# Layer-0 start-up: the conditioning vector, its broadcast, and the first shift and scale modulation columns moved further onto the tensor engine

A Trainium2 kernel in Tile, reviewed for correctness before it was run.

## The reference

~~~python
import jax
import jax.numpy as jnp
from jax import lax
import numpy as np
D_MODEL = 1024
BATCH = 1
SEQ = 512
DEPTH = 2
GRID_W = 64
CTX_LEN = 256
EPS = 1e-6
N_MOD = 6
HEAD_DIM = 64
N_Q_HEADS = D_MODEL // 128
N_KV_HEADS = N_Q_HEADS // 4
Q_GROUP = N_Q_HEADS // N_KV_HEADS
Q_W = N_Q_HEADS * HEAD_DIM
KV_W = N_KV_HEADS * HEAD_DIM
Q_BLOCK = 128
ROPE_THETA = 10000.0
ROPE_AXIS_DIM = HEAD_DIM // 2
ROPE_FREQS = ROPE_AXIS_DIM // 2
GMLP_CHUNK = 128
GMLP_GROUPS = 4
GMLP_WIDTH = D_MODEL // 2
GMLP_GROUP_W = GMLP_WIDTH // GMLP_GROUPS
GLA_HEADS = 4
GLA_QK_W = D_MODEL // 4
GLA_V_W = D_MODEL // 2
GLA_DK = GLA_QK_W // GLA_HEADS
GLA_DV = GLA_V_W // GLA_HEADS
GLA_RANK = 16
GLA_TAU = 16.0
GLA_CHUNK = 64
FFN_HIDDEN = 128 * ((8 * D_MODEL // 3 + 127) // 128)
CONV_WIDTH = 3
IN_SPLITS = (GMLP_WIDTH, GMLP_WIDTH, Q_W, KV_W, KV_W, GLA_QK_W, GLA_QK_W, GLA_V_W, GLA_RANK, GLA_RANK, GLA_V_W, D_MODEL, D_MODEL, D_MODEL)
IN_WIDTH = sum(IN_SPLITS)
kernel_name = "hybrid_gated_branch_diffusion_block"
def rms_norm(x, g):
    xf = x.astype(jnp.float32)
    y = xf * lax.rsqrt(jnp.mean(xf * xf, axis=-1, keepdims=True) + EPS)
    return (y * g.astype(jnp.float32)).astype(x.dtype)
def adaln(cond, w, b):
    m = jax.nn.silu(cond) @ w + b
    return m.reshape(cond.shape[0], 1, N_MOD, D_MODEL)
def modulate(h, shift, scale):
    return h * (1 + scale) + shift
def split_in(p):
    out, start = [], 0
    for w in IN_SPLITS:
        out.append(p[..., start:start + w])
        start += w
    return out
def to_heads(p, n_heads, dim):
    return p.reshape(p.shape[0], p.shape[1], n_heads, dim)
def axial_rope_tables(n_tokens, dtype):
    rows = n_tokens // GRID_W
    t_row = jnp.repeat(jnp.arange(rows, dtype=jnp.int32), GRID_W)
    t_col = jnp.tile(jnp.arange(GRID_W, dtype=jnp.int32), rows)
    inv_freq = ROPE_THETA ** (-jnp.arange(ROPE_FREQS, dtype=jnp.float32) / ROPE_FREQS)
    ang_r = t_row.astype(jnp.float32)[:, None] * inv_freq
    ang_c = t_col.astype(jnp.float32)[:, None] * inv_freq
    return (jnp.cos(ang_r).astype(dtype)[:, None, :], jnp.sin(ang_r).astype(dtype)[:, None, :],
            jnp.cos(ang_c).astype(dtype)[:, None, :], jnp.sin(ang_c).astype(dtype)[:, None, :])
def rope_half(x, cos, sin):
    x1, x2 = x[..., :ROPE_FREQS], x[..., ROPE_FREQS:]
    return jnp.concatenate([x1 * cos - x2 * sin, x1 * sin + x2 * cos], axis=-1)
def apply_axial_rope(x, tables):
    cr, sr, cc, sc = tables
    return jnp.concatenate([rope_half(x[..., :ROPE_AXIS_DIM], cr, sr),
                            rope_half(x[..., ROPE_AXIS_DIM:], cc, sc)], axis=-1)
def block_attention(q, k, v):
    b, t = q.shape[0], q.shape[1]
    nb = t // Q_BLOCK
    qb = q.reshape(b, nb, Q_BLOCK, N_KV_HEADS, Q_GROUP, HEAD_DIM).transpose(1, 0, 2, 3, 4, 5)
    scale = HEAD_DIM ** -0.5
    def one_block(qi):
        s = jnp.einsum('bqhgd,bkhd->bhgqk', qi, k).astype(jnp.float32) * scale
        p = jax.nn.softmax(s, axis=-1).astype(v.dtype)
        return jnp.einsum('bhgqk,bkhd->bqhgd', p, v)
    o = lax.map(one_block, qb)
    return o.transpose(1, 0, 2, 3, 4, 5).reshape(b, t, Q_W)
def chunk_gmlp(u, v, norm_g, w_s, b_s):
    b, t, _ = u.shape
    n = t // GMLP_CHUNK
    u = jax.nn.gelu(u)
    v = rms_norm(jax.nn.gelu(v).reshape(b, n, GMLP_CHUNK, GMLP_GROUPS, GMLP_GROUP_W),
                 norm_g.reshape(GMLP_GROUPS, GMLP_GROUP_W))
    f = jnp.einsum('gij,bnjgc->bnigc', w_s, v) + b_s.T[:, :, None]
    return u * f.reshape(b, t, GMLP_WIDTH)
def gla_inputs(p_q, p_k, p_v, p_af, p_ab, w_a2, b_a):
    b, t, _ = p_q.shape
    q = to_heads(p_q, GLA_HEADS, GLA_DK) * (GLA_DK ** -0.5)
    k = to_heads(p_k, GLA_HEADS, GLA_DK)
    v = to_heads(p_v, GLA_HEADS, GLA_DV)
    def log_decay(a1, w2, b2):
        z = (a1 @ w2 + b2).astype(jnp.float32)
        return (jax.nn.log_sigmoid(z) / GLA_TAU).reshape(b, t, GLA_HEADS, GLA_DK)
    return q, k, v, log_decay(p_af, w_a2[0], b_a[0]), log_decay(p_ab, w_a2[1], b_a[1])
def gla_chunked(q, k, v, log_a, s0):
    b, t, h, dk = q.shape
    dv = v.shape[-1]
    n = t // GLA_CHUNK
    q = q.astype(jnp.float32).reshape(b, n, GLA_CHUNK, h, dk)
    k = k.astype(jnp.float32).reshape(b, n, GLA_CHUNK, h, dk)
    v = v.astype(jnp.float32).reshape(b, n, GLA_CHUNK, h, dv)
    cum = jnp.cumsum(log_a.astype(jnp.float32).reshape(b, n, GLA_CHUNK, h, dk), axis=2)
    cum_last = cum[:, :, -1:]
    q_in = q * jnp.exp(cum)
    k_in = k * jnp.exp(-cum)
    k_st = k * jnp.exp(cum_last - cum)
    mask = jnp.tril(jnp.ones((GLA_CHUNK, GLA_CHUNK), dtype=bool))
    att = jnp.where(mask, jnp.einsum('bnihd,bnjhd->bnhij', q_in, k_in), 0.0)
    o = jnp.einsum('bnhij,bnjhv->bnihv', att, v)
    u = jnp.einsum('bnjhd,bnjhv->nbhdv', k_st, v)
    decay = jnp.exp(cum_last[:, :, 0]).transpose(1, 0, 2, 3)
    def step(s, inp):
        d, u_n = inp
        return d[..., None] * s + u_n, s
    s_final, s_in = lax.scan(step, s0.astype(jnp.float32), (decay, u))
    o = o + jnp.einsum('bnihd,nbhdv->bnihv', q_in, s_in)
    return o.reshape(b, t, h, dv), s_final
def gla_chunked_reverse(q, k, v, log_a, s0):
    o, s = gla_chunked(q[:, ::-1], k[:, ::-1], v[:, ::-1], log_a[:, ::-1], s0)
    return o[:, ::-1], s
def gla_output(o, r, g):
    b, t = o.shape[0], o.shape[1]
    o = rms_norm(o, g.reshape(GLA_HEADS, GLA_DV)).reshape(b, t, GLA_V_W)
    return (o * jax.nn.silu(r.astype(jnp.float32))).astype(r.dtype)
def merge_branches(gate_logits, y_a, y_b, y_c, w_a, w_b, w_c, w_o):
    g_a, g_b, g_c = gate_logits
    merged = (jax.nn.sigmoid(g_a) * (y_a @ w_a) + jax.nn.sigmoid(g_b) * (y_b @ w_b)
              + jax.nn.sigmoid(g_c) * (y_c @ w_c))
    return merged @ w_o
def conv_ffn(h, w_up, cw, cb, w_down):
    t = h.shape[1]
    half = CONV_WIDTH // 2
    a = h @ w_up
    ap = jnp.pad(a, ((0, 0), (half, half), (0, 0)))
    a = cb + sum(ap[:, j:j + t] * cw[j] for j in range(CONV_WIDTH))
    g, val = jnp.split(a, 2, axis=-1)
    return (jax.nn.silu(g) * val) @ w_down
def setup_inputs(seed: int = 0) -> dict:
    key = jax.random.key(seed)
    ks = jax.random.split(key, 26)
    f32 = jnp.float32
    nrm = lambda k, shape, scale: jax.random.normal(k, shape, f32) * scale
    gain = lambda k, shape: 1.0 + 0.02 * jax.random.normal(k, shape, f32)
    F2 = 2 * FFN_HIDDEN
    return {
        'x': nrm(ks[0], (BATCH, SEQ, D_MODEL), 1.0),
        'c': nrm(ks[1], (BATCH, D_MODEL), 1.0),
        'ctx': nrm(ks[2], (BATCH, CTX_LEN, D_MODEL), 1.0),
        'c_ctx': nrm(ks[3], (D_MODEL,), 1.0),
        'w_ada': nrm(ks[4], (DEPTH, D_MODEL, N_MOD * D_MODEL), 0.5 * D_MODEL ** -0.5),
        'b_ada': nrm(ks[5], (DEPTH, N_MOD * D_MODEL), 0.02),
        'norm1_g': gain(ks[6], (DEPTH, D_MODEL)),
        'norm2_g': gain(ks[7], (DEPTH, D_MODEL)),
        'w_in': nrm(ks[8], (DEPTH, D_MODEL, IN_WIDTH), D_MODEL ** -0.5),
        'q_norm_g': gain(ks[9], (DEPTH, HEAD_DIM)),
        'k_norm_g': gain(ks[10], (DEPTH, HEAD_DIM)),
        'gmlp_norm_g': gain(ks[11], (DEPTH, GMLP_WIDTH)),
        'w_spatial': nrm(ks[12], (DEPTH, GMLP_GROUPS, GMLP_CHUNK, GMLP_CHUNK), 0.5 * GMLP_CHUNK ** -0.5),
        'b_spatial': gain(ks[13], (DEPTH, GMLP_GROUPS, GMLP_CHUNK)),
        'w_alpha2': nrm(ks[14], (DEPTH, 2, GLA_RANK, GLA_QK_W), GLA_RANK ** -0.5),
        'b_alpha': nrm(ks[15], (DEPTH, 2, GLA_QK_W), 0.02),
        'gla_norm_g': gain(ks[16], (DEPTH, GLA_V_W)),
        'w_br_a': nrm(ks[17], (DEPTH, GMLP_WIDTH, D_MODEL), GMLP_WIDTH ** -0.5),
        'w_br_b': nrm(ks[18], (DEPTH, Q_W, D_MODEL), Q_W ** -0.5),
        'w_br_c': nrm(ks[19], (DEPTH, GLA_V_W, D_MODEL), GLA_V_W ** -0.5),
        'w_out': nrm(ks[20], (DEPTH, D_MODEL, D_MODEL), D_MODEL ** -0.5),
        'w_ffn_up': nrm(ks[21], (DEPTH, D_MODEL, F2), D_MODEL ** -0.5),
        'conv_w': nrm(ks[22], (DEPTH, CONV_WIDTH, F2), CONV_WIDTH ** -0.5),
        'conv_b': nrm(ks[23], (DEPTH, F2), 0.02),
        'w_ffn_down': nrm(ks[24], (DEPTH, FFN_HIDDEN, D_MODEL), FFN_HIDDEN ** -0.5),
        'final_norm_g': gain(ks[25], (D_MODEL,)),
    }
def reference(x, c, ctx, c_ctx, w_ada, b_ada, norm1_g, norm2_g, w_in, q_norm_g, k_norm_g,
              gmlp_norm_g, w_spatial, b_spatial, w_alpha2, b_alpha, gla_norm_g, w_br_a, w_br_b,
              w_br_c, w_out, w_ffn_up, conv_w, conv_b, w_ffn_down, final_norm_g):
    rope_tab = axial_rope_tables(x.shape[1], x.dtype)
    xc = ctx
    for l in range(DEPTH):
        last = l == DEPTH - 1
        mod_x = adaln(c, w_ada[l], b_ada[l])
        mod_c = adaln(c_ctx[None], w_ada[l], b_ada[l])
        hx = modulate(rms_norm(x, norm1_g[l]), mod_x[:, :, 0], mod_x[:, :, 1])
        hc = modulate(rms_norm(xc, norm1_g[l]), mod_c[:, :, 0], mod_c[:, :, 1])
        px = split_in(hx @ w_in[l])
        pc = split_in(hc @ w_in[l])
        kc = rms_norm(to_heads(pc[3], N_KV_HEADS, HEAD_DIM), k_norm_g[l])
        vc = to_heads(pc[4], N_KV_HEADS, HEAD_DIM)
        qx = apply_axial_rope(rms_norm(to_heads(px[2], N_Q_HEADS, HEAD_DIM), q_norm_g[l]), rope_tab)
        kx = apply_axial_rope(rms_norm(to_heads(px[3], N_KV_HEADS, HEAD_DIM), k_norm_g[l]), rope_tab)
        vx = to_heads(px[4], N_KV_HEADS, HEAD_DIM)
        att_x = block_attention(qx, jnp.concatenate([kc, kx], axis=1), jnp.concatenate([vc, vx], axis=1))
        qgc, kgc, vgc, lfc, lbc = gla_inputs(*pc[5:10], w_alpha2[l], b_alpha[l])
        s0 = jnp.zeros((xc.shape[0], GLA_HEADS, GLA_DK, GLA_DV), jnp.float32)
        oc_f, sc_f = gla_chunked(qgc, kgc, vgc, lfc, s0)
        oc_b, sc_b = gla_chunked_reverse(qgc, kgc, vgc, lbc, s0)
        qgx, kgx, vgx, lfx, lbx = gla_inputs(*px[5:10], w_alpha2[l], b_alpha[l])
        ox_f, _ = gla_chunked(qgx, kgx, vgx, lfx, sc_f)
        ox_b, _ = gla_chunked_reverse(qgx, kgx, vgx, lbx, sc_b)
        gla_x = gla_output(ox_f + ox_b, px[10], gla_norm_g[l])
        gm_x = chunk_gmlp(px[0], px[1], gmlp_norm_g[l], w_spatial[l], b_spatial[l])
        mix_x = merge_branches(px[11:14], gm_x, att_x, gla_x, w_br_a[l], w_br_b[l], w_br_c[l], w_out[l])
        x_mid = x + mod_x[:, :, 2] * mix_x
        hx2 = modulate(rms_norm(x_mid, norm2_g[l]), mod_x[:, :, 3], mod_x[:, :, 4])
        x = x_mid + mod_x[:, :, 5] * conv_ffn(hx2, w_ffn_up[l], conv_w[l], conv_b[l], w_ffn_down[l])
        if not last:
            qc = rms_norm(to_heads(pc[2], N_Q_HEADS, HEAD_DIM), q_norm_g[l])
            att_c = block_attention(qc, kc, vc)
            gla_c = gla_output(oc_f + oc_b, pc[10], gla_norm_g[l])
            gm_c = chunk_gmlp(pc[0], pc[1], gmlp_norm_g[l], w_spatial[l], b_spatial[l])
            mix_c = merge_branches(pc[11:14], gm_c, att_c, gla_c, w_br_a[l], w_br_b[l], w_br_c[l], w_out[l])
            xc_mid = xc + mod_c[:, :, 2] * mix_c
            hc2 = modulate(rms_norm(xc_mid, norm2_g[l]), mod_c[:, :, 3], mod_c[:, :, 4])
            xc = xc_mid + mod_c[:, :, 5] * conv_ffn(hc2, w_ffn_up[l], conv_w[l], conv_b[l], w_ffn_down[l])
    return rms_norm(x, final_norm_g)
_drawn_inputs = setup_inputs
def setup_inputs(seed=0):
    import zlib
    import numpy as np
    out = dict(_drawn_inputs(seed))
    spreads = {}
    factors = {'ctx': 2.753,
     'norm1_g': 7.33,
     'norm2_g': 6.413,
     'q_norm_g': 8.0,
     'k_norm_g': 8.0,
     'gmlp_norm_g': 8.0,
     'b_spatial': 8.0,
     'b_alpha': 8.0,
     'gla_norm_g': 8.0,
     'conv_b': 6.905,
     'final_norm_g': 2.811}
    for name, (base, spread) in spreads.items():
        noise = np.random.default_rng([zlib.crc32(name.encode()), seed]).standard_normal(out[name].shape)
        drawn = base * np.exp(spread * noise) if base else spread * noise
        out[name] = jnp.asarray(drawn.astype(out[name].dtype))
    for name, factor in factors.items():
        out[name] = (out[name] * factor).astype(out[name].dtype)
    return out
~~~

## The kernel before

This version passed the check below.

Parts that the change does not touch are left out, as marked.

~~~python
import math
from contextlib import ExitStack
import numpy as np
import concourse.bass as bass
import concourse.tile as tile
from concourse import mybir
from concourse._compat import with_exitstack
F32 = mybir.dt.float32
F32R = mybir.dt.float32r
I32 = mybir.dt.int32
AF = mybir.ActivationFunctionType
ALU = mybir.AluOpType
PSUM = bass.MemoryType.PSUM
P = 128
D = 1024
KT = 8
TX = 512
TC = 256
TA = TX + TC
EPS = 1e-6
HID = 2816
NH = HID // P
GELU_C = 0.7978845608028654
GELU_A = 0.044715
RS2 = 0.7071067811865476
SWAP = [(i + 16) % 32 for i in range(32)]
C_N1, C_N2, C_BADA, C_QG, C_QGP, C_KG, C_KGP, C_GMG, C_BAL, C_GLG, C_CW, C_CB = (
    0, 8, 16, 64, 65, 66, 67, 68, 72, 76, 80, 80 + 132)
C_LAYER = 80 + 132 + 44
C_FNG = 2 * C_LAYER
C_EPS = C_FNG + 8
C_EPS4 = C_EPS + 1
NCV = C_EPS + 2
GLA_FILL = ((2, (2, 2, 3, 3, 2, 3, 5), (3, 1, 3, 4, 3, 5, 4)),
            (3, (3, 3, 3, 3, 3, 3, 3), (3, 3, 3, 2, 3, 4, 4)))
ATT_FILL = ((3, 6, 3.5, 2.0, 0.968), (3, 1, 4.5, 1.255, 0.972))
PIECE = ((2, 1), (2, 2))
ADA_DOWN = (2, 3)
WAITING = (2, 3)
WAITING_O = (0, 2)
FB_W = (416, 512, 256)
@with_exitstack
def hybrid_kernel(ctx: ExitStack, tc: tile.TileContext, A: dict, out: bass.AP):
    nc = tc.nc
    V, S, G, TE = nc.vector, nc.scalar, nc.gpsimd, nc.tensor
    cnt = [0]
    ph = ["init"]
    pace = [None, None]
    def opened(name, bufs=1, **kw):
        cm = tc.tile_pool(name=name, bufs=bufs, **kw)
# ... lines 51 to 53 left out
    def T(pl, shape, tag, dt=F32, bufs=None):
        cnt[0] += 1
        return pl.tile(shape, dt, tag=tag, name=f"{ph[0]}__{tag}_{cnt[0]}", **({} if bufs is None else {"bufs": bufs}))
    cp = ctx.enter_context(tc.tile_pool(name="const", bufs=1))
    wp = ctx.enter_context(tc.tile_pool(name="w", bufs=1))
    tp = ctx.enter_context(tc.tile_pool(name="tmp", bufs=1))
    hp = ctx.enter_context(tc.tile_pool(name="h", bufs=1))
    def tmp(w=TA, dt=F32):
        return T(tp, [P, w], "t", dt, bufs=4)
    def ftmp(w=TA, dt=F32):
        return T(tp, [P, w], "f", dt, bufs=2)
    ident = T(cp, [P, P], "ident")
    G.dma_start(out=ident, in_=A["ident"])
    cv = T(cp, [P, NCV], "cv")
    G.dma_start(out=cv, in_=A["cvec"])
    ones = T(cp, [P, 3, P], "ones")
    G.dma_start(out=ones, in_=A["ones"])
    mods = [T(cp, [P, 48, 2], f"mods{l}") for l in range(2)]
    amod = T(cp, [P, 8, 2], "amod")
    def wload(src, n=D):
        raw = T(wp, [P, D], "wr", bufs=4)
        nc.sync.dma_start(out=raw[:, :n], in_=src)
        return raw
    def ada_load(pl, src, nb):
        w = T(pl, [P, D], "wa", bufs=nb)
        nc.sync.dma_start(out=w, in_=src)
        return w
    def ada_tile(pl, cond, l, j, nb=2):
        w = ada_load(pl, A["w_ada"][l, j], nb)
        for i in range(2):
            junk = T(pl, [P, D], "junk", dt=mybir.dt.bfloat16, bufs=1)
            V.scalar_tensor_tensor(junk, w, 1.0, cond[:, i, :], ALU.mult, ALU.mult, accum_out=mods[l][:, j, i:i + 1])
    def ada(pl, cond, l, chunks, nb=2):
        for ch in chunks:
            for kt in range(KT):
                old, ph[0] = ph[0], f"ada{l}"
                with tc.issue_after(pace[0].ins):
                    ada_tile(pl, cond, l, ch * 8 + kt, nb)
                    if kt == KT - 1:
                        ada_bias(l, ch)
                ph[0] = old
                yield
    psb = ctx.enter_context(tc.tile_pool(name="psb", bufs=3, space=PSUM))
    psm = ctx.enter_context(tc.tile_pool(name="psm", bufs=2, space=PSUM))
    def pair_of_banks():
        t = T(psb, [P, 1024], "big")
        return [t[:, :512], t[:, 512:]]
    def bank():
        return [T(psm, [P, 512], "sm")]
    def mix(*parts):
        return [p_[0] for p_ in parts] + [p_[1] for p_ in parts if len(p_) > 1]
    def first_mod(k):
        raw = ada_load(condp, A["w_ada0"][k], 6)
        ps, = bank()
        for q in range(KT):
            TE.matmul(out=ps[0:2, 0:P], lhsT=condT[:, 0, q, :], rhs=raw[:, q * P:(q + 1) * P],
                      start=(q == 0), stop=(q == KT - 1))
        b = C_BADA
        m = mods[0]
        with ExitStack() if k == 0 else tc.issue_after(pace[0].ins):
            ada_tile(condp, cond, 0, 8 + k, 6)
        S.activation(m[:, 8 + k, :], m[:, 8 + k, :], AF.Identity, bias=cv[:, b + 8 + k:b + 9 + k])
        V.scalar_tensor_tensor(amod[:, k, :], m[:, 8 + k, :], 1.0, cv[:, C_N1 + k:C_N1 + k + 1].to_broadcast([P, 2]),
                               ALU.add, ALU.mult)
        shr = T(xin, [2, P], "shr", bufs=2)
        S.copy(out=shr, in_=ps[0:2, 0:P])
        yield
        TE.transpose(ps[:, 256:258], shr, ident[0:2, 0:2])
        S.activation(m[:, k, :], ps[:, 256:258], AF.Identity, bias=cv[:, b + k:b + k + 1])
        yield
    def ada_bias(l, ch):
        c0 = l * C_LAYER + C_BADA + ch * 8
        m = mods[l][:, ch * 8:ch * 8 + 8, :]
        V.tensor_tensor(out=m, in0=m, in1=cv[:, c0:c0 + 8].unsqueeze(2).to_broadcast([P, 8, 2]), op=ALU.add)
    def drain(gen, n=None):
        while n is None or n > 0:
            if next(gen, "end") == "end":
                return
            if n is not None:
                n -= 1
    def ranges(W):
        return [(0, 0, TX)] if W == TX else [(0, 0, TX), (1, TX, TA)]
    def colmm(ps, lhsT, rhs, W):
        for _, a, b in ranges(W):
            TE.matmul(out=ps[:, a:b], lhsT=lhsT, rhs=rhs[:, a:b], start=True, stop=True)
    def rstd_of(ps, n):
        y0 = tmp()
        S.activation(y0[:, :n], ps, AF.Abs_reciprocal_sqrt, bias=cv[:, C_EPS:C_EPS + 1])
        y2 = tmp()
        S.activation(y2[:, :n], y0[:, :n], AF.Square, scale=RS2)
        V.scalar_tensor_tensor(y2[:, :n], ps, EPS, y2[:, :n], ALU.add, ALU.mult)
        V.scalar_tensor_tensor(y0[:, :n], y2[:, :n], 1.5, y0[:, :n], ALU.subtract, ALU.mult, reverse0=True)
        return y0
    def acc_sq(ss, first, x):
        n = x.shape[-1]
        if first:
            S.activation(ss[:, :n], x, AF.Square)
        else:
            sq = tmp()
            S.activation(sq[:, :n], x, AF.Square)
            V.tensor_tensor(out=ss[:, :n], in0=ss[:, :n], in1=sq[:, :n], op=ALU.add)
    def norm_r(ss, n, ps=None, sq=None):
        ps = bank()[0] if ps is None else ps
        if sq is not None:
            TE.matmul(out=ps[:, :n], lhsT=ones[:, 0, :], rhs=ss[:, :n], start=True, stop=False)
            TE.matmul(out=ps[:, :n], lhsT=ones[:, 0, :], rhs=sq[:, :n], start=False, stop=True)
            return rstd_of(ps[:, :n], n)
        TE.matmul(out=ps[:, :n], lhsT=ones[:, 0, :], rhs=ss[:, :n], start=True, stop=True)
        return rstd_of(ps[:, :n], n)
    def htiles():
        return ([T(hp, [P, TA], "hh", F32R, bufs=8) for _ in range(KT)],
                [T(hp, [P, TA], "hl", F32R, bufs=8) for _ in range(KT)])
    def set_amod(l, gcol, scale_ch):
        c = l * C_LAYER + gcol
        V.scalar_tensor_tensor(amod, mods[l][:, scale_ch * 8:scale_ch * 8 + 8, :], 1.0,
                               cv[:, c:c + 8].unsqueeze(2).to_broadcast([P, 8, 2]), ALU.add, ALU.mult)
    def h_tile(l, x, k, rg, r, shift_ch, h):
        i, a, b = rg
# ... lines 172 to 175 left out
        V.scalar_tensor_tensor(t[:, :n], x[:, a:b], amod[:, k, i:i + 1], r[:, :n], ALU.mult, ALU.mult)
        S.activation(hi, t[:, :n], AF.Identity, bias=sh)
        return V.scalar_tensor_tensor(lo, t[:, :n], sh, hi.bitcast(F32), ALU.add, ALU.subtract)
    def split(hi, lo, src):
        S.copy(out=hi, in_=src)
        return V.tensor_tensor(out=lo, in0=src, in1=hi.bitcast(F32), op=ALU.subtract)
    def wsplit(raw, n):
        wh = T(wp, [P, 512], "wh", F32R, bufs=4)
        wl = T(wp, [P, 512], "wl", F32R, bufs=4)
        with tc.high_priority(8):
            pace[1] = split(wh[:, :n], wl[:, :n], raw)
        return wh, wl
    def wsplits(raw, K, keep=None):
        if keep is not None:
            hi, lo = [T(*keep[:3], F32R, bufs=keep[3])[:, :K * P] for _ in range(2)]
            cuts = [(a, min(a + 512, K * P)) for a in range(0, K * P, 512)]
            for a, b in cuts:
                split(hi[:, a:b], lo[:, a:b], raw[:, a:b])
            return [(hi[:, a:b], lo[:, a:b]) for a, b in cuts]
        return [wsplit(raw[:, k0 * P:min(k0 + 4, K) * P], min(4, K - k0) * P) for k0 in range(0, K, 4)]
    def mm3(ps, w, k, K, hi, lo, rg):
        c = (k % 4) * P
        a_h, a_l = w[k // 4][0][:, c:c + P], w[k // 4][1][:, c:c + P]
        f, e = (k == 0), (k == K - 1)
        for _, a, b in rg:
            TE.matmul(out=ps[:, a:b], lhsT=a_h, rhs=hi[k][:, a:b], start=f, stop=False)
            TE.matmul(out=ps[:, a:b], lhsT=a_h, rhs=lo[k][:, a:b], start=False, stop=False)
        for _, a, b in rg:
            TE.matmul(out=ps[:, a:b], lhsT=a_l, rhs=hi[k][:, a:b], start=False, stop=e)
    def mtile_g(psb, raw, K, hi, lo, rg, every=8):
        ps = T(psb, [P, 1024], "big")
        if isinstance(rg, int):
            rg = ranges(rg)
        w = wsplits(raw, K)
        for k in range(K):
            mm3(ps, w, k, K, hi, lo, rg)
            if k % every == every - 1 and k < K - 1:
                yield
        return ps
    def mtile(*a):
        g = mtile_g(*a)
        while True:
            try:
                next(g)
            except StopIteration as e:
                return e.value
    def gelu2(dst, ps, t):
        S.activation(t, ps, AF.Square)
        V.scalar_tensor_tensor(t, t, 1.0 / GELU_A, ps, ALU.add, ALU.mult)
        S.activation(t, t, AF.Tanh, scale=GELU_C * GELU_A)
        V.scalar_tensor_tensor(dst, t, 1.0, ps, ALU.add, ALU.mult)
    spill, xsp = A["spill"], A["xsp"]
    ph[0] = "start"
    cond_cm, condp = opened("cond0")
    x_cm, xin = opened("xin")
    condT = T(xin, [P, 2, KT, 2], "condT")
    nc.sync.dma_start(out=condT[:, 0], in_=A["condT"])
    xres = []
    for k in range(KT):
        t = T(xin, [P, TA], "xin", bufs=8)
        nc.sync.dma_start(out=t, in_=A["xc"][:, k, :])
        xres.append(t)
    S.activation(condT[:, 1], condT[:, 0], AF.Tanh, scale=0.5)
    warm = T(xin, [P, 2], "warm")
    S.activation(warm, condT[:, 1, 0, :], AF.Abs_reciprocal_sqrt)
    V.scalar_tensor_tensor(condT[:, 0], condT[:, 1], 1.0, condT[:, 0], ALU.add, ALU.mult)
    V.tensor_scalar(out=condT[:, 0], in0=condT[:, 0], scalar1=0.5, scalar2=None, op0=ALU.mult)
    h = htiles()
    ss = T(xin, [P, TA], "ss")
    for k in range(KT):
        acc_sq(ss, k == 0, xres[k])
    cond = T(condp, [P, 2, D], "cond")
    onef = T(xin, [P, P], "onef")
    G.memset(onef, 1.0)
    for i in range(2):
        for q0, pc in zip((0, 4), pair_of_banks()):
            for q in range(q0, q0 + 4):
                dg = T(xin, [P, P], "dg", bufs=8)
                V.tensor_scalar(out=dg, in0=ident, scalar1=condT[:, 0, q, i:i + 1], scalar2=None, op0=ALU.mult)
                TE.matmul(out=pc[:, (q - q0) * P:(q - q0 + 1) * P], lhsT=onef, rhs=dg, start=True, stop=True)
            S.copy(out=cond[:, i, q0 * P:(q0 + 4) * P], in_=pc)
    rr = []
    for l in range(2):
        W = TA if l == 0 else TX
        ntx = 6 if l == 0 else 4
        lc = l * C_LAYER
        hh, hl = h
        R = ATT_FILL[l]
        ev = PIECE[l]
        ph[0] = f"L{l}fb"
        def h_next(k, rg):
            return h_tile(l, xres[k], k, rg, rr[rg[0]], 0, h)
        vs_cm, vsp = opened("vst%d" % l, side="right")
        vst = [T(vsp, [P, 256], "vst", F32R, bufs=6) for _ in range(6)]
        qgs = T(vsp, [P, 2], "qgs")
        gv_cm, gvp = opened("gv%d" % l, side="right")
        gv = [T(gvp, [P, 512], "gv", bufs=6) for _ in range(6)]
        atok = [T(gvp, [P, 32], "atok", bufs=6) for _ in range(6)]
        al_cm, alp = opened("al%d" % l, side="right")
        wsp = T(alp, [P, 4, P], "wsp")
        bsp = T(alp, [P, 4, P], "bsp")
        v2 = [T(alp, [P, 512], "v2", bufs=6) for _ in range(ntx)]
        ssv = T(alp, [P, 24], "ssv")
        def v_part(tok):
            t = tmp()
            gelu2(v2[tok], v2[tok], t[:, :512])
            for g in range(4):
                j = ftmp()
                S.activation(j[:, :P], v2[tok][:, g * P:(g + 1) * P], AF.Square,
                             accum_out=ssv[:, tok * 4 + g:tok * 4 + g + 1])
        order = (0, 1, 2) if l == 0 else (1, 0, 2)
        for gi in order:
            n = FB_W[gi]
            toks = range(ntx if gi == 1 else 6)
            if l == 0:
                if gi == 1:
                    pss = bank() + bank() + pair_of_banks() + pair_of_banks()
                elif gi == 2:
                    pss = mix(pair_of_banks(), bank(), pair_of_banks(), bank())
            elif gi == 1:
                pss = bank() + bank() + pair_of_banks()
                pn, spare = pair_of_banks()
            elif gi == 0:
                pss = [spare] + pair_of_banks() + bank() + bank() + pair_of_banks()[:1]
            else:
                pss = mix(pair_of_banks(), pair_of_banks()) + bank() + bank()
            begin = gi == order[0]
            if begin and l == 0:
                ada0 = ada(condp, cond, 0, (2,), 6)
                fm = [first_mod(k) for k in range(KT)]
                pn = pair_of_banks()
                rr = [norm_r(ss[:, a:b], b - a, pn[i]) for i, a, b in ranges(TA)]
                next(fm[0])
                next(fm[0])
            if gi == 2:
                pss = [p_[:, :n] for p_ in pss]
                for tk in toks:
                    a, b = tk * P, (tk + 1) * P
                    ps = pss[tk]
                    for k in range(KT):
                        wh, wl = [w_[:, (k % 2) * n:(k % 2 + 1) * n] for w_ in w[k // 2]]
                        TE.matmul(out=ps, lhsT=hh[k][:, a:b], rhs=wh, start=(k == 0), stop=False)
                        TE.matmul(out=ps, lhsT=hh[k][:, a:b], rhs=wl, start=False, stop=False)
                        TE.matmul(out=ps, lhsT=hl[k][:, a:b], rhs=wh, start=False, stop=(k == 7))
                    if tk % 2:
                        S.copy(out=gv[tk][:, 256:512], in_=ps)
                    else:
                        V.tensor_copy(out=gv[tk][:, 256:512], in_=ps)
                continue
            if gi == 0 and l == 0:
                pss = pair_of_banks() + pair_of_banks() + pair_of_banks()
            pss = [p_[:, :n] for p_ in pss]
            for k in range(KT):
                if begin and l == 1:
                    if k >= len(early):
                        drain(ahead, 1)
                    wh, wl = early[k]
                else:
                    if k % 2 == 0:
                        raw = wload(A["w_fb%d" % gi][l, :, k * n:(k + 2) * n], 2 * n)
                    wh, wl = wsplit(raw[:, (k % 2) * n:(k % 2 + 1) * n], n)
                if begin and l == 0:
                    for rg in ranges(W):
                        pace[0] = h_next(k, rg)
                    for k_ in ((1, 2, 1) if k == 0 else (k + 2, k + 1)):
                        if k_ < KT:
                            next(fm[k_])
                elif gi == 0 and l == 1:
                    h_next(k, (1, TX, TA))
                if begin and l == 1 and k == 4:
                    rr.append(norm_r(sss[1], TC, pn))
                for tk in toks:
                    a, b = tk * P, (tk + 1) * P
                    TE.matmul(out=pss[tk], lhsT=hh[k][:, a:b], rhs=wh[:, :n], start=(k == 0), stop=False)
                    TE.matmul(out=pss[tk], lhsT=hh[k][:, a:b], rhs=wl[:, :n], start=False, stop=False)
                    TE.matmul(out=pss[tk], lhsT=hl[k][:, a:b], rhs=wh[:, :n], start=False, stop=(k == 7))
                pace[0] = pace[1]
                if l == 0 and gi == 1:
                    drain(ada0, 1)
            if begin:
                with tc.issue_after(pace[1].ins):
                    V.tensor_scalar(out=qgs, in0=cv[:, lc + C_QG:lc + C_QG + 2], scalar1=0.125, scalar2=None,
                                    op0=ALU.mult)
                nc.sync.dma_start(out=wsp, in_=A["wsp"][l])
                nc.sync.dma_start(out=bsp, in_=A["bsp"][l])
                if l == 0:
                    nc.sync.dma_start(out=A["csp"], in_=cond[0:1])
            if gi == 0:
                close(x_cm)
            if order.index(gi) == 1:
                w = []
                for k in range(0, KT, 4):
                    w += wsplits(wload(A["w_fb2"][l, :, k * FB_W[2]:(k + 4) * FB_W[2]]), KT)
            for tk in toks:
                ps = pss[tk]
                if gi == 0:
                    S.copy(out=atok[tk], in_=ps[:, 128:160])
                    v4 = vst[tk].rearrange("p (a b) -> p a b", b=64)
                    src = ps[:, 0:128].rearrange("p (a b) -> p a b", b=64)
                    split(v4[:, 0:4:3, :], v4[:, 1:3, :], src)
                    V.tensor_copy(out=gv[tk][:, 0:256], in_=ps[:, 160:416])
                elif tk % 2:
                    S.copy(out=v2[tk], in_=ps)
                else:
                    V.tensor_copy(out=v2[tk], in_=ps)
        for tk in range(ntx):
            v_part(tk)
        if l == 0:
            close(cond_cm)
        yp_cm, yp = opened("y%d" % l)
        def ytile():
            return T(yp, [P, W], "y", F32R, bufs=12 if l == 0 else 14), T(yp, [P, W], "y", F32R, bufs=12 if l == 0 else 14)
        ph[0] = f"L{l}gla"
        yc_h, yc_l = [], []
# ... lines 390 to 399 left out
        for tk in range(6):
            TE.transpose(at[0:32, tk * P:(tk + 1) * P], atok[tk], ident)
        S.copy(out=a1T, in_=at[0:32, :TA])
        def gla_decay(pair):
            ep, em, dcs = [], [], []
            for hd in (2 * pair, 2 * pair + 1):
                pz = T(psb, [P, 1024], "big")
                colmm(pz, w2[:, hd, :], a1T, TA)
                ba = cv[:, lc + C_BAL + hd:lc + C_BAL + hd + 1]
                e_ = T(gp, [P, TA], "E+", bufs=3)
                z_ = T(gp, [P, TA], "E-", bufs=3)
                S.activation(e_, pz[:, :TA], AF.Abs, bias=ba)
                V.tensor_scalar(out=z_, in0=pz[:, :TA], scalar1=ba, scalar2=0.0, op0=ALU.add, op1=ALU.min)
                ex = S.activation(e_, e_, AF.Exp, scale=-1.0)
                ep.append(e_)
                em.append(z_)
            with tc.issue_after(ex.ins):
                for e_ in ep:
                    S.activation(e_, e_, AF.Ln, bias=1.0)
            yield ep, em, dcs
            for z_, e_ in zip(em, ep):
                V.tensor_tensor(out=z_, in0=z_, in1=e_, op=ALU.subtract)
                V.tensor_tensor_scan(z_[0:64], smask[0:64], z_[0:64], 0.0, ALU.mult, ALU.add)
                V.tensor_tensor_scan(z_[64:128, ::-1], smask[64:128], z_[64:128, ::-1], 0.0, ALU.mult, ALU.add)
                S.activation(e_, z_, AF.Exp, scale=1.0 / 16)
                S.activation(z_, z_, AF.Exp, scale=-1.0 / 16)
                dec = T(gp, [P, 12], "dec", bufs=4)
                e3 = e_.rearrange("p (c j) -> p c j", j=64)
# ... lines 428 to 438 left out
        def gate_now(m):
# ... lines 440 to 443 left out
            pre[m] = T(yp, [P, W], "pre", bufs=3)
            S.activation(pre[m], pg[:, :W], AF.Tanh, scale=0.5)
            ph[0] = old
        u2 = gmlp_u(0)
        ph[0] = f"L{l}gla"
        decay = gla_decay(0)
        first = next(decay)
        gate_now(5)
        ph[0] = f"L{l}gmlp"
        rv = T(alp, [P, 24], "rv")
        rw = T(alp, [P, 24], "rw")
        n4 = ntx * 4
        V.tensor_scalar(out=ssv[:, :n4], in0=ssv[:, :n4], scalar1=1.0 / P, scalar2=4 * EPS, op0=ALU.mult, op1=ALU.add)
        S.activation(rv[:, :n4], ssv[:, :n4], AF.Abs_reciprocal_sqrt)
        S.activation(rw[:, :n4], rv[:, :n4], AF.Square, scale=RS2)
        V.tensor_tensor(out=rw[:, :n4], in0=rw[:, :n4], in1=ssv[:, :n4], op=ALU.mult)
        V.scalar_tensor_tensor(rv[:, :n4], rw[:, :n4], 1.5, rv[:, :n4], ALU.subtract, ALU.mult, reverse0=True)
        for tk in range(ntx):
            V.tensor_tensor(out=v2[tk].rearrange("p (g c) -> p g c", c=P), in0=v2[tk].rearrange("p (g c) -> p g c", c=P),
                            in1=rv[:, tk * 4:tk * 4 + 4].unsqueeze(2).to_broadcast([P, 4, P]), op=ALU.mult)
        ya_h, ya_l = [], []
        def gmlp_f(g, u2):
            pf = T(psb, [P, 1024], "big")
            for tk in range(ntx):
                TE.matmul(out=pf[:, tk * P:(tk + 1) * P], lhsT=v2[tk][:, g * P:(g + 1) * P], rhs=wsp[:, g, :],
                          start=True, stop=True)
            f = ftmp()
            V.scalar_tensor_tensor(f[:, :W].rearrange("p (n i) -> p n i", i=P), pf[:, :W].rearrange("p (n i) -> p n i", i=P),
                                   cv[:, lc + C_GMG + g:lc + C_GMG + g + 1],
                                   bsp[:, g, :].unsqueeze(1).to_broadcast([P, ntx, P]), ALU.mult, ALU.add)
            V.scalar_tensor_tensor(f[:, :W], f[:, :W], 0.5, u2[:, :W], ALU.mult, ALU.mult)
            hi, lo = ytile()
# ... lines 476 to 492 left out
        def merge(name, step, gate, yh, yl, mo, every, ahead=0, ths=None):
            ths = {} if ths is None else ths
            for m in range(8):
                for m_ in (range(ahead + 1) if m == 0 else (m,) if m > ahead and m not in ths else ()):
                    old, ph[0] = ph[0], f"L{l}{name}"
                    pg = yield from mtile_g(psb, wload(A["w_g"][l, gate * 8 + m_]), KT, hh, hl, W, every)
                    ph[0] = f"L{l}{name}"
                    ths[m_] = ftmp()
                    S.activation(ths[m_][:, :W], pg[:, :W], AF.Tanh, scale=0.5)
                    ph[0] = old
                    yield
                th = ths.pop(m)
                old, ph[0] = ph[0], f"L{l}{name}"
                if m % 2 == 0:
                    raw = wload(A["w_br"][l, gate * 4 + m // 2])
                if len(mo) > 3:
                    drain(*mo[3])
                py = yield from mtile_g(psb, raw[:, (m % 2) * 512:(m % 2 + 1) * 512], 4, yh, yl, W,
                                        1 if every == 1 else 4)
                pace[0] = V.scalar_tensor_tensor(th[:, :W], th[:, :W], 1.0, py[:, :W], ALU.add, ALU.mult)
                if step > 0:
                    pv = T(mo[0], [P, W], "pv", bufs=1 + l)
                    nc.sync.dma_start(out=pv[:, :W], in_=spill[m, :, :W])
                    V.tensor_tensor(out=th[:, :W], in0=th[:, :W], in1=pv[:, :W], op=ALU.add)
                if step < 2:
# ... lines 518 to 850 left out
        def two_parts(src, K, ah, al, done, ll, shift_ch, keep, nkeep, late, ahead=None, apart=()):
# ... lines 852 to 855 left out
            for n_, rg in enumerate(rgs):
                for x_, m in enumerate(range(KT) if n_ == 0 else second):
# ... lines 858 to 875 left out
                    for k in range(k0, K):
                        mm3(ps, w, k, K, ah, al, [rg])
                    if n_ == 0 and (m >= 6 or m in extra):
                        kept[m] = w, None
                    done(n_, rg, m, ps)
                    if n_ == 1 and m in apart:
                        acc_sq(apart[m], True, xm[m][:, rg[1]:rg[2]])
                    else:
                        acc_sq(sss[n_], x_ == 0, xm[m][:, rg[1]:rg[2]])
                    if n_ == 1 and x_ == 1:
                        rr[:] = [norm_r(sss[0], rgs[0][2] - rgs[0][1])]
                    if n_ == 1 and x_ >= 5 and ahead is not None:
                        drain(ahead, 1)
                    if n_ == 1 and x_ >= 4:
                        for k in (2 * x_ - 8, 2 * x_ - 7):
                            if ll is None:
                                final(rgs[0], rr[0], k)
                            else:
                                h_tile(ll, xm[k], k, rgs[0], rr[0], shift_ch, h)
            return sss[1]
        def wo_done(n_, rg, m, ps):
            _, a, b = rg
            x0 = ftmp()
            nc.sync.dma_start(out=x0[:, a:b], in_=A["xc"][:, m, a:b] if l == 0 else xsp[m, :, a:b])
            resid(m, ps, rg, 2, x0[:, a:b])
        nk = 2 if l == 0 else 4
# ... lines 902 to 908 left out
        def up_half(j, half, pu=None):
# ... lines 910 to 912 left out
            ac = T(fp, [P, W], "ac", bufs=4)
            cwt = [cv[:, lc + C_CW + tap * 44 + jj:lc + C_CW + tap * 44 + jj + 1] for tap in range(3)]
            S.activation(ac, pu[:, :W], AF.Identity, bias=cv[:, lc + C_CB + jj:lc + C_CB + jj + 1], scale=cwt[1])
            for _, a, b in ranges(W):
                V.scalar_tensor_tensor(ac[:, a + 1:b], pu[:, a:b - 1], cwt[0], ac[:, a + 1:b], ALU.mult, ALU.add)
                pace[0] = V.scalar_tensor_tensor(ac[:, a:b - 1], pu[:, a + 1:b], cwt[2], ac[:, a:b - 1], ALU.mult, ALU.add)
            return ac
        def up(j):
            pus = [None, None]
            if j == 0:
                pus = [T(psb, [P, 1024], "big") for _ in range(2)]
                ws = [wsplits(wload(A["w_up"][l, half * NH]), KT) for half in range(2)]
                for n_, rg in enumerate(rgs):
                    for k in range(KT):
                        for i in range(2):
                            mm3(pus[i], ws[i], k, KT, h[0], h[1], [rg])
                        if n_ == 0 and k == 3:
                            rr.append(norm_r(ss1, rgs[1][2] - rgs[1][1]))
                            for k_ in range(KT):
                                h_tile(l, xm[k_], k_, rgs[1], rr[1], 3, h)
            g_ = up_half(j, 0, pus[0])
            v_ = up_half(j, 1, pus[1])
            th = ftmp()
            S.activation(th[:, :W], g_, AF.Tanh, scale=0.5)
            V.scalar_tensor_tensor(th[:, :W], th[:, :W], 1.0, g_, ALU.add, ALU.mult)
            V.scalar_tensor_tensor(th[:, :W], th[:, :W], 0.5, v_, ALU.mult, ALU.mult)
            hi = T(fp, [P, W], "act", F32R, bufs=18)
# ... lines 940 to 944 left out
        groups = [(0, 8), (8, 16), (16, 22)]
        for gi, (g0, g1) in enumerate(groups):
            for j in range(g0, g1):
                if j not in acts:
# ... lines 949 to 957 left out
            def final(rg, r, k):
                _, a, b = rg
                x_ = xm[k][:, a:b]
                V.scalar_tensor_tensor(x_, x_, cv[:, C_FNG + k:C_FNG + k + 1], r[:, :b - a], ALU.mult, ALU.mult)
                nc.sync.dma_start(out=out[:, k, a:b], in_=x_)
            def down_done(n_, rg, m, ps):
                resid(m, ps, rg, 5, xm[m][:, rg[1]:rg[2]])
                if l == 0 and n_ == 0:
                    nc.sync.dma_start(out=xsp[m], in_=xm[m][:, :TX])
            def fb_ahead():
                n = FB_W[1]
                for k in range(0, KT, 2):
                    raw = wload(A["w_fb1"][1, :, k * n:(k + 2) * n], 2 * n)
                    for i in range(2):
                        early.append(wsplit(raw[:, i * n:(i + 1) * n], n))
                        yield
            if last:
                early = []
# ... lines 976 to 981 left out
            for m in range(KT):
                raw = wload(A["w_dn"][l, m, :, g0 * P:g1 * P], (g1 - g0) * P)
                ps = mtile(psb, raw, g1 - g0, ah, al, W)
                for rg in ranges(W):
                    resid(m, ps, rg, 5, xm[m][:, rg[1]:rg[2]])
# ... lines 987 to 992 left out
        else:
            r = norm_r(ss1, 256, sq=sq5[5])
            for k in range(KT):
                x_ = xm[k][:, 256:]
                if k % 2 == 0:
                    yo = T(fp, [P, 2, 256], "act", bufs=18)
                V.scalar_tensor_tensor(yo[:, k % 2, :], x_, cv[:, C_FNG + k:C_FNG + k + 1], r[:, :256],
                                       ALU.mult, ALU.mult)
                if k % 2:
                    nc.sync.dma_start(out=out[:, k - 1:k + 1, 256:], in_=yo)
        close(ff_cm)
        if l == 0:
            close(cond_cm)
        else:
            close(x_cm)
def _mt(w):
    L, K, M = w.shape
    return np.ascontiguousarray(
        w.reshape(L, K // P, P, M // P, P).transpose(0, 3, 2, 1, 4).reshape(L, M // P, P, K))
def _pc(v):
    return v.reshape(-1, P).T
def _layout(I):
    I = {k: np.asarray(v) for k, v in I.items()}
    L = 2
    f32 = np.float32
    A = {}
    xc = np.concatenate([I["x"][0], I["ctx"][0]], axis=0)
    A["xc"] = np.ascontiguousarray(xc.T.reshape(KT, P, TA).transpose(1, 0, 2))
    wa = I["w_ada"]
    A["w_ada0"] = _mt(wa[:1, :, :D])[0]
    cT = np.stack([I["c"].reshape(D), I["c_ctx"].reshape(D)], axis=1)
    A["condT"] = np.ascontiguousarray(cT.reshape(KT, P, 2).transpose(1, 0, 2))
    A["w_ada"] = np.ascontiguousarray(wa.transpose(0, 2, 1).reshape(L, 48, P, D))
    w = I["w_in"]
    o = np.cumsum([0, 512, 512, 512, 128, 128, 256, 256, 512, 16, 16, 512, 1024, 1024, 1024])
    u, v, q, k, vv, gq, gk, gv, af, ab, r, ga, gb, gc = [w[:, :, o[i]:o[i + 1]] for i in range(14)]
    groups = [np.concatenate([vv, af, ab, gv[:, :, :256]], axis=2), v, gv[:, :, 256:]]
    for i, g in enumerate(groups):
        n = g.shape[2]
        A["w_fb%d" % i] = np.ascontiguousarray(g.reshape(L, KT, P, n).transpose(0, 2, 1, 3).reshape(L, P, KT * n))
    A["w_u"], A["w_k"], A["w_gq"], A["w_gk"], A["w_r"] = _mt(u), _mt(k)[:, 0], _mt(gq), _mt(gk), _mt(r)
    A["w_k"] = np.ascontiguousarray(A["w_k"])
    perm = np.concatenate([np.concatenate([np.arange(t * 64, t * 64 + 64), np.arange((t + 4) * 64, (t + 4) * 64 + 64)])
                           for t in range(4)])
    A["w_q"] = _mt(q[:, :, perm])
    A["w_g"] = np.concatenate([_mt(ga), _mt(gb), _mt(gc)], axis=1)
    br = []
    for name in ("w_br_a", "w_br_b", "w_br_c"):
        b = I[name]
        if name == "w_br_b":
            b = b[:, perm, :]
        t = _mt(b)
        br.append(t.reshape(L, 4, 2, P, 512).transpose(0, 1, 3, 2, 4).reshape(L, 4, P, 1024))
    A["w_br"] = np.ascontiguousarray(np.concatenate(br, axis=1))
    A["w_o"], A["w_up"], A["w_dn"] = _mt(I["w_out"]), _mt(I["w_ffn_up"]), _mt(I["w_ffn_down"])
    A["wsp"] = np.ascontiguousarray(I["w_spatial"].transpose(0, 3, 1, 2))
    A["bsp"] = np.ascontiguousarray(np.broadcast_to(I["b_spatial"][:, None], (L, P, 4, P)))
# ... lines 1050 to 1056 left out
    for l in range(L):
        cols += [_pc(I["norm1_g"][l]), _pc(I["norm2_g"][l]), _pc(I["b_ada"][l])]
        for n in ("q_norm_g", "k_norm_g"):
            g = I[n][l]
            cols += [np.tile(g, 2)[:, None], np.tile(g[sw], 2)[:, None]]
# ... lines 1062 to 1069 left out
    cols += [np.full((P, 1), EPS, f32), np.full((P, 1), 4 * EPS, f32)]
    A["cvec"] = np.ascontiguousarray(np.concatenate(cols, axis=1).astype(f32, copy=False))
    A["ident"] = np.eye(P, dtype=f32)
    bd = np.zeros((P, P), f32)
    bd[:64, :64] = 1.0 / 64
    bd[64:, 64:] = 1.0 / 64
    A["ones"] = np.ascontiguousarray(np.stack([np.full((P, P), 1.0 / D, f32), bd, np.full((P, P), 1.0 / P, f32)], axis=1))
    t = np.arange(TX)
    inv = (f32(10000.0) ** (-np.arange(16, dtype=f32) / f32(16))).astype(f32)
# ... lines 1079 to 1082 left out
    A["cs"] = np.ascontiguousarray(np.stack([np.tile(np.cos(ang), (2, 1)), np.tile(np.sin(ang) * sgn, (2, 1))],
# ... lines 1084 to 1089 left out
def kernel(**inputs):
# ... lines 1091 to 1094 left out
    A = {}
    for n, a in arrays.items():
        A[n] = nc.dram_tensor(n, a.shape, mybir.dt.from_np(a.dtype), kind="ExternalInput").ap()
    A["spill"] = nc.dram_tensor("spill", (KT, P, TA), F32, kind="Internal").ap()
    A["csp"] = nc.dram_tensor("csp", (1, 2, D), F32, kind="Internal").ap()
    A["xsp"] = nc.dram_tensor("xsp", (KT, P, TX), F32, kind="Internal").ap()
    o = nc.dram_tensor("outT", (P, KT, TX), F32, kind="ExternalOutput").ap()
    with tile.TileContext(nc) as tc:
        with tc.manual_schedule(engines={mybir.EngineType.PE}):
            hybrid_kernel(tc, A, o)
    r = _run(nc, [arrays], core_ids=[0])
# ... lines 1106 to 1108 left out
~~~

## The change

The change shortens the start of layer 0. The conditioning vector is transposed once, written to DRAM and read back broadcast to all partitions, instead of being rebuilt with sixteen diagonal matmuls. `first_mod` now computes shift columns for every k and scale columns for even k on the tensor engine. It uses four 32-column tiles side by side and folds their four partial sums with a small selector matmul. The two norm matmuls get separate PSUM tiles and are interleaved with the first modulation step.

~~~diff
--- before.py
+++ after.py
@@ -101,26 +101,33 @@
     def bank():
         return [T(psm, [P, 512], "sm")]
     def mix(*parts):
         return [p_[0] for p_ in parts] + [p_[1] for p_ in parts if len(p_) > 1]
-    def first_mod(k):
-        raw = ada_load(condp, A["w_ada0"][k], 6)
+    def first_mod(k, raws=None):
+        on_pe = (0, 8) if k % 2 == 0 else (0,)
+        raws = raws or [ada_load(condp, A["w_ada0"][c + k], 6) for c in on_pe]
         ps, = bank()
-        for q in range(KT):
-            TE.matmul(out=ps[0:2, 0:P], lhsT=condT[:, 0, q, :], rhs=raw[:, q * P:(q + 1) * P],
-                      start=(q == 0), stop=(q == KT - 1))
+        for c, raw in zip(on_pe, raws):
+            for q in range(KT):
+                g = (q % 4) * 32
+                TE.matmul(out=ps[g:g + 32, c * 16:c * 16 + P], lhsT=condz[:, q, :], rhs=raw[:, q * P:(q + 1) * P],
+                          start=(q < 4), stop=(q >= 4))
         b = C_BADA
         m = mods[0]
-        with ExitStack() if k == 0 else tc.issue_after(pace[0].ins):
-            ada_tile(condp, cond, 0, 8 + k, 6)
-        S.activation(m[:, 8 + k, :], m[:, 8 + k, :], AF.Identity, bias=cv[:, b + 8 + k:b + 9 + k])
+        shr = T(xin, [P, 2 * P], "shr", bufs=2)
+        n = len(on_pe) * P
+        S.copy(out=shr[:, :n], in_=ps[:, :n])
+        if len(on_pe) == 1:
+            with tc.issue_after(pace[0].ins):
+                ada_tile(condp, cond, 0, 8 + k, 6)
+            S.activation(m[:, 8 + k, :], m[:, 8 + k, :], AF.Identity, bias=cv[:, b + 8 + k:b + 9 + k])
+        yield
+        for i, c in enumerate(on_pe):
+            o = 256 + 2 * i
+            TE.matmul(out=ps[:, o:o + 2], lhsT=shr[:, i * P:(i + 1) * P], rhs=sel, start=True, stop=True)
+            S.activation(m[:, c + k, :], ps[:, o:o + 2], AF.Identity, bias=cv[:, b + c + k:b + c + k + 1])
         V.scalar_tensor_tensor(amod[:, k, :], m[:, 8 + k, :], 1.0, cv[:, C_N1 + k:C_N1 + k + 1].to_broadcast([P, 2]),
                                ALU.add, ALU.mult)
-        shr = T(xin, [2, P], "shr", bufs=2)
-        S.copy(out=shr, in_=ps[0:2, 0:P])
-        yield
-        TE.transpose(ps[:, 256:258], shr, ident[0:2, 0:2])
-        S.activation(m[:, k, :], ps[:, 256:258], AF.Identity, bias=cv[:, b + k:b + k + 1])
         yield
     def ada_bias(l, ch):
         c0 = l * C_LAYER + C_BADA + ch * 8
         m = mods[l][:, ch * 8:ch * 8 + 8, :]
@@ -229,32 +236,38 @@
     cond_cm, condp = opened("cond0")
     x_cm, xin = opened("xin")
     condT = T(xin, [P, 2, KT, 2], "condT")
     nc.sync.dma_start(out=condT[:, 0], in_=A["condT"])
+    S.activation(condT[:, 1], condT[:, 0], AF.Tanh, scale=0.5)
+    warm = T(xin, [P, 2], "warm")
+    S.activation(warm, condT[:, 1, 0, :], AF.Abs_reciprocal_sqrt)
+    condz = T(xin, [P, KT, 32], "condz")
+    G.memset(condz, 0.0)
+    condr = T(xin, [P, 2, KT], "condr")
+    V.scalar_tensor_tensor(condT[:, 0], condT[:, 1], 1.0, condT[:, 0], ALU.add, ALU.mult)
+    V.tensor_scalar(out=condr.rearrange("p i q -> p q i"), in0=condT[:, 0], scalar1=0.5, scalar2=None, op0=ALU.mult)
+    V.tensor_scalar(out=condz[:, :, 0:2], in0=condT[:, 0], scalar1=0.5, scalar2=None, op0=ALU.mult)
+    sel = T(xin, [P, 2], "sel")
+    V.tensor_tensor(out=sel, in0=ident[:, 0:2], in1=ident[:, 32:34], op=ALU.add)
+    V.tensor_tensor(out=sel, in0=sel, in1=ident[:, 64:66], op=ALU.add)
+    V.tensor_tensor(out=sel, in0=sel, in1=ident[:, 96:98], op=ALU.add)
+    pc, = bank()
+    TE.transpose(pc[0:2 * KT, 0:P], condr.rearrange("p i q -> p (i q)"), ident)
+    crow = T(xin, [2 * KT, P], "crow")
+    V.tensor_copy(out=crow, in_=pc[0:2 * KT, 0:P])
     xres = []
     for k in range(KT):
         t = T(xin, [P, TA], "xin", bufs=8)
         nc.sync.dma_start(out=t, in_=A["xc"][:, k, :])
         xres.append(t)
-    S.activation(condT[:, 1], condT[:, 0], AF.Tanh, scale=0.5)
-    warm = T(xin, [P, 2], "warm")
-    S.activation(warm, condT[:, 1, 0, :], AF.Abs_reciprocal_sqrt)
-    V.scalar_tensor_tensor(condT[:, 0], condT[:, 1], 1.0, condT[:, 0], ALU.add, ALU.mult)
-    V.tensor_scalar(out=condT[:, 0], in0=condT[:, 0], scalar1=0.5, scalar2=None, op0=ALU.mult)
+    raws0 = [ada_load(condp, A["w_ada0"][c], 6) for c in (0, 8)]
+    nc.sync.dma_start(out=A["csp"][0].rearrange("i (q p) -> (i q) p", p=P), in_=crow)
+    cond = T(condp, [P, 2, D], "cond")
+    nc.sync.dma_start(out=cond, in_=A["csp"][0].partition_broadcast(P))
     h = htiles()
     ss = T(xin, [P, TA], "ss")
     for k in range(KT):
         acc_sq(ss, k == 0, xres[k])
-    cond = T(condp, [P, 2, D], "cond")
-    onef = T(xin, [P, P], "onef")
-    G.memset(onef, 1.0)
-    for i in range(2):
-        for q0, pc in zip((0, 4), pair_of_banks()):
-            for q in range(q0, q0 + 4):
-                dg = T(xin, [P, P], "dg", bufs=8)
-                V.tensor_scalar(out=dg, in0=ident, scalar1=condT[:, 0, q, i:i + 1], scalar2=None, op0=ALU.mult)
-                TE.matmul(out=pc[:, (q - q0) * P:(q - q0 + 1) * P], lhsT=onef, rhs=dg, start=True, stop=True)
-            S.copy(out=cond[:, i, q0 * P:(q0 + 4) * P], in_=pc)
     rr = []
     for l in range(2):
         W = TA if l == 0 else TX
         ntx = 6 if l == 0 else 4
@@ -301,13 +314,16 @@
                 pss = mix(pair_of_banks(), pair_of_banks()) + bank() + bank()
             begin = gi == order[0]
             if begin and l == 0:
                 ada0 = ada(condp, cond, 0, (2,), 6)
-                fm = [first_mod(k) for k in range(KT)]
-                pn = pair_of_banks()
-                rr = [norm_r(ss[:, a:b], b - a, pn[i]) for i, a, b in ranges(TA)]
+                fm = [first_mod(k, raws0 if k == 0 else None) for k in range(KT)]
+                pn = [pair_of_banks()[0][:, :b - a] for _, a, b in ranges(TA)]
                 next(fm[0])
-                next(fm[0])
+                for i, a, b in ranges(TA):
+                    TE.matmul(out=pn[i], lhsT=ones[:, 0, :], rhs=ss[:, a:b], start=True, stop=True)
+                    if i == 0:
+                        next(fm[0])
+                rr = [rstd_of(pn[i], b - a) for i, a, b in ranges(TA)]
             if gi == 2:
                 pss = [p_[:, :n] for p_ in pss]
                 for tk in toks:
                     a, b = tk * P, (tk + 1) * P
@@ -357,10 +373,8 @@
                     V.tensor_scalar(out=qgs, in0=cv[:, lc + C_QG:lc + C_QG + 2], scalar1=0.125, scalar2=None,
                                     op0=ALU.mult)
                 nc.sync.dma_start(out=wsp, in_=A["wsp"][l])
                 nc.sync.dma_start(out=bsp, in_=A["bsp"][l])
-                if l == 0:
-                    nc.sync.dma_start(out=A["csp"], in_=cond[0:1])
             if gi == 0:
                 close(x_cm)
             if order.index(gi) == 1:
                 w = []
@@ -1018,9 +1032,9 @@
     A = {}
     xc = np.concatenate([I["x"][0], I["ctx"][0]], axis=0)
     A["xc"] = np.ascontiguousarray(xc.T.reshape(KT, P, TA).transpose(1, 0, 2))
     wa = I["w_ada"]
-    A["w_ada0"] = _mt(wa[:1, :, :D])[0]
+    A["w_ada0"] = _mt(wa[:1, :, :2 * D])[0]
     cT = np.stack([I["c"].reshape(D), I["c_ctx"].reshape(D)], axis=1)
     A["condT"] = np.ascontiguousarray(cT.reshape(KT, P, 2).transpose(1, 0, 2))
     A["w_ada"] = np.ascontiguousarray(wa.transpose(0, 2, 1).reshape(L, 48, P, D))
     w = I["w_in"]
~~~

## The check

The check is the build for the chip, then a run in the instruction-level simulator with its race detector on. The run must end, and the outputs must be finite and agree with the reference within bounds. The ways it can end:

A. it passes
B. a data race: two accesses to the same memory (SBUF, PSUM or DRAM) that nothing orders, a PSUM bank conflict among them
C. a semaphore race: a wait that different increments can meet, or an increment or clear that is not ordered with a wait and can change what the wait sees
D. deadlock or hang: instructions wait on each other for ever, whether the build finds the cycle, the simulator stops, or the run times out
E. NaN or inf turns up in an output or on the way
F. wrong values: finite, but they differ from the reference by more than the check allows
G. a read of memory that was never written or still holds another tile's data, or an access out of bounds
H. the build refuses the kernel: no space, an operand or instruction that the hardware rules do not allow, or a check of the builder such as low-precision accumulation
I. the chip stops the program with an error

## The review, before the run

**Column-tiled matmuls (least trusted place).** `ps[g:g + 32, c * 16:c * 16 + P]` with `g = (q % 4) * 32` writes quadrants 0, 32, 64 and 96.
- For c=0 the columns are 0..127; for c=8 they are 128..255.
- Each quadrant gets q and q+4. `start=(q < 4)` opens the group and `stop=(q >= 4)` closes it.
- The PSUM page of the Trainium skill puts the clearing region at bank × quadrant, so the four open groups do not disturb each other.
- The c=8 pass clears bits in the same bank only after the c=0 sums are complete, and clearing leaves data alone.
- `condz` is 32 wide and zeroed before columns 0:2 are filled, so all 128 partitions of `ps[:, :n]` are written before `S.copy`.
- The doubt is whether the builder accepts an fp32 output starting at partition 96. The TensorE page lists 0/32/64/96 as legal column positions, and the operands are plain F32, not F32R.

**Selector fold.** `sel[p, j]` is 1 where p % 32 == j, as a sum of four identity slices. `shr.T @ sel` therefore adds the four partial sums into `[P, 2]`. The columns 256..257 and 258..259 do not overlap the partials. The second matmul shares a bank with the activation that reads the first result; Tile serialises same-bank accesses within a tile. For odd k only 128 columns of `shr` are written, and only those are read.

**Layout.** `_mt(wa[:1, :, :2 * D])[0]` has 16 tiles, and the largest index `c + k` is 14. `raw[p, q*P+m]` pairs with `condz[p, q, i]`, so the result matches `mods[:, c + k, i]`. The bias column `b + c + k` matches too. Odd k keeps the vector path with its own bias activation.

**Conditioning broadcast.** `condr` is ordered (i, q), so transposed row i*8+q holds `cond[i, q*128:(q+1)*128]`. This agrees with `"i (q p) -> (i q) p"`. The `csp` write and the broadcast read go through one DRAM tensor. Tile must order them; `spill` and `xsp` already rely on the same tracking. The later `csp` reader gets the same contents although the old store is gone. `condT[:, 0]` is now left without the 0.5 factor, but both consumers, `condr` and `condz`, apply it.

**Generator order.** `fm[0]` is advanced twice around the norm matmuls.
- Trip k=0 advances 1, 2, 1. Later trips advance k+2 then k+1, and trip 6 finishes `fm[7]`.
- `amod[:, k]` is therefore ready before `h_next(k)`.
- The first `issue_after(pace[0].ins)` comes at k=1, after `h_next(0)` set `pace[0]`.

**PSUM slots.** `big` has 3 slots: two `pn` tiles, then three `pss` tiles. The first `pss` tile takes the free slot. The other two wait for the readers in `rstd_of`, which need no later PE work. `sm` has 2 slots, in the order `pc`, fm0, fm1, fm2 and so on. At most two generators are live, and each older one finishes earlier in PE order.

**SBUF slots.**
- `wa` has 6: fm0 to fm2 use exactly six, and fm3 reuses fm0's after its matmuls. fm4 can take slots that the matmuls of fm1 and fm2 free, which are earlier on PE. No cycle.
- `shr` has 2: fm2 waits for fm0's fold, which is earlier on PE.
- `xin` shrinks, because eight `dg` tiles and `onef` go. `close(x_cm)` comes after every `fm` is exhausted.

**Numerics.** All sums stay fp32; only the summation order changes. `rr` receives the same two norms as before.

**Remaining doubts.** Builder rules for partition 96, accumulation tracking that ignores quadrants, and the DRAM round trip.

Chances: A 76%, B 4%, C 1%, D 3%, E 1%, F 4%, G 2%, H 8%, I 1%.

Forecast: A

## The result

The version passed the check. It also gave the right result on a Trainium2 chip.

## Which parts matter

Each of these was run through the same check:

- the change without its part at lines 247 to 256 (from `cond = T(condp, [P, 2, D], "cond")`) of the kernel before: gave wrong values ("output 0 (1, 512, 1024): relative error 7.063e-01 (under 2e-2 is asked for); farthest at (0, 28, 94): -11.828564643859863 for 2.984780788421631")

## Why

The check and a chip run show the whole change works. The one run with a part left out concerns the conditioning vector; the other places rest on the code and the pass.

**The factor of one half.** Before the change, `V.tensor_scalar(out=condT[:, 0], in0=condT[:, 0], scalar1=0.5, ...)` finished silu in place, so every reader of `condT[:, 0]` got the right value. After it, `condT[:, 0]` stays at twice silu. The 0.5 is applied on the way out, once into `condr` and once into `condz`. This holds because no third reader is shown: the diagonal block at lines 247 to 256 is deleted with the same change.

The run that kept that block ended with finite wrong values, relative error 7.063e-01. The code explains it. The block rebinds `cond` to a second tile and fills it through `scalar1=condT[:, 0, q, i:i + 1]`, so `cond` holds twice the vector. The vector path, `ada_tile`, reads that `cond`. In the printed code it makes layer 0's odd-k scale columns and chunk 2 from that tile, before the bias is added; `csp` is filled from `crow` and stays right. The columns made with `condz` stay right, so the modulation is partly doubled. No run patched only the 0.5 into that variant, so the mechanism is a reading, though a direct one.

**The broadcast.** `condr` is laid out `[P, 2, KT]`, so transposed row `i*8+q` holds 128 entries of condition i. The store through `"i (q p) -> (i q) p"` matches. Swapping i and q would mix both conditions. The `partition_broadcast` read depends on the `crow` store through `csp`. No semaphore is written by hand, so Tile's tracking supplies the order. The race detector was on and the run passed.

**Column tiles in one bank.** The four values of `g = (q % 4) * 32` put partial sums in four quadrants. In each pass over `c`, `start=(q < 4)` opens each quadrant once, and q+4 adds to it. The PSUM page of the Trainium skill gives the clearing region as bank × written quadrant, and says clearing touches bits, not data. The pass for c=8 therefore leaves the finished sums of c=0 intact. With `start=(q == 0)`, three quadrants would depend on bits left by earlier work.

**Padding to 32.** `condz` has 32 columns with zeros in 2:32, so each matmul writes all 32 partitions of its quadrant. `S.copy(out=shr[:, :n], in_=ps[:, :n])` reads all 128. A two-column operand would leave 120 partitions unwritten, and `S.copy` would read them. Not run.

**Trip order.** `fm[0]` is advanced twice before the loop. Trip 0 advances 1, 2, 1; trip k then advances k+2 and k+1. The second half of `fm[k]`, which writes `amod[:, k, :]`, is thus emitted in trip k-1 for k of 1 and above, and before the loop for k=0, so before `h_next(k)`. `shr` and `sm` each have two slots, and `fm[3]` first needs one after the fold of `fm[1]`, which trip 0 already emitted.

The evidence does not isolate the column tiling, the selector fold, the PSUM tiles of the norms or the reordered loads. It does not measure whether the start became faster.

## On a chip

The version gave the right result on a Trainium2 chip, so the result for this input is known there. A simulator pass alone would have left open whether silicon keeps the written bits per bank × quadrant for the column-tiled groups, which the PSUM page reports as measured on trn2. The order of the store to `csp` and the broadcast read was within the scope of the race detector, which covers DRAM; on a chip the DMA page names a wait on the completion semaphore as what gives that order.

## The review in hindsight

The forecast was right. The step that matters most is this one: "`condT[:, 0]` is now left without the 0.5 factor, but both consumers, `condr` and `condz`, apply it." The run that kept the old block, and with it a third consumer, ended in finite wrong values with a relative error of 7.063e-01. The review had found the coupling, though it gave it one sentence and did not add that the deletion of the diagonal block is what makes it safe.

Its least trusted place, the column-tiled matmuls, held. The argument by bank × quadrant and the check that all 128 partitions are written before `S.copy` were sound. The 8% for a builder refusal, for which partition 96 was a named doubt, was answered by the build. The slot counts for `wa`, `sm` and `shr` agree with the trip order. No real flaw is shown.

## What to carry to other kernels

When a change moves a scale factor out of a shared buffer and into its consumers, list every reader of that buffer and check that each one applies the factor or is removed; here one old reader left in place gave a relative error of 7.063e-01. When partial sums are spread over 32-partition quadrants of one bank, check that each quadrant has its own opening matmul and that every partition read afterwards was written. When data goes through DRAM and back, find what makes the read wait for the store, since sharing a queue does not order them.
